# Layer-norm tail: how ScalarE produces the high half of the even column blocks, its instruction order, and the matching PE wait

A Trainium2 kernel in raw Bass, reviewed for correctness before it was run.

## The reference

~~~python
import math
import jax, jax.numpy as jnp
from jax import lax
import numpy as np
D_MODEL = 2048
BATCH = 1
SEQ = 256
DEPTH = 2
SB_HEADS = 8
SB_HEAD_DIM = 128
SB_WIDTH = SB_HEADS * SB_HEAD_DIM
QUERY_BLOCK = 128
SSM_WIDTH = D_MODEL // 4
SSM_GROUP = 16
SSM_GROUPS = SSM_WIDTH // SSM_GROUP
SSM_STATE = 64
SCAN_CHUNK = 128
DT_MIN = 1e-3
DT_MAX = 1e-1
MEM_TOKENS = 256
MEM_HEADS = 4
MEM_HEAD_DIM = 128
MEM_WIDTH = MEM_HEADS * MEM_HEAD_DIM
N_BRANCHES = 3
IN_WIDTH = 3 * SB_WIDTH + SSM_WIDTH + MEM_WIDTH + N_BRANCHES * D_MODEL
D_FF = ((8 * D_MODEL + 3 * 256 - 1) // (3 * 256)) * 256
DN_ALPHA = (2 * DEPTH) ** 0.25
DN_BETA = (8 * DEPTH) ** -0.25
LN_EPS = 1e-5
kernel_name = "hybrid_sb_s5_mem_deepnorm"
def _layer_norm(x, g, b):
    xf = x.astype(jnp.float32)
    mu = jnp.mean(xf, axis=-1, keepdims=True)
    var = jnp.mean(jnp.square(xf - mu), axis=-1, keepdims=True)
    return ((xf - mu) * lax.rsqrt(var + LN_EPS) * g + b).astype(x.dtype)
def _stick_breaking_attention(q, k, v):
    bsz, seq, heads, dh = q.shape
    scale = dh ** -0.5
    outs = []
    for i in range(seq // QUERY_BLOCK):
        q0 = i * QUERY_BLOCK
        k_end = q0 + QUERY_BLOCK
        z = jnp.einsum('bqhd,bkhd->bhqk', q[:, q0:k_end], k[:, :k_end]).astype(jnp.float32) * scale
        t_idx = q0 + jnp.arange(QUERY_BLOCK)
        s_idx = jnp.arange(k_end)
        causal = s_idx[None, :] < t_idx[:, None]
        log1m = jnp.where(causal, jax.nn.log_sigmoid(-z), 0.0)
        after = lax.cumsum(log1m, axis=3, reverse=True) - log1m
        logw = jnp.where(causal, jax.nn.log_sigmoid(z) + after, -jnp.inf)
        w = jnp.exp(logw).astype(v.dtype)
        outs.append(jnp.einsum('bhqk,bkhd->bqhd', w, v[:, :k_end]))
    return jnp.concatenate(outs, axis=1)
def _ssm_combine(left, right):
    a1, b1 = left
    a2, b2 = right
    return a1 * a2, a2 * b1 + b2
def _s5(u, lam_re, lam_im, log_dt, b_re, b_im, c_re, c_im, d_skip):
    f32 = jnp.float32
    bsz, seq, _ = u.shape
    uf = u.astype(f32)
    lam = lax.complex(lam_re.astype(f32), lam_im.astype(f32))
    dt = jnp.exp(log_dt.astype(f32))[:, None]
    lam_bar = jnp.exp(lam * dt)
    b_bar = ((lam_bar - 1.0) / lam)[..., None] * lax.complex(b_re.astype(f32), b_im.astype(f32))
    c = lax.complex(c_re.astype(f32), c_im.astype(f32))
    n_chunks = seq // SCAN_CHUNK
    u_chunks = uf.reshape(bsz, n_chunks, SCAN_CHUNK, SSM_GROUPS, SSM_GROUP).transpose(1, 0, 2, 3, 4)
    def chunk_step(h_prev, uc):
        bu = jnp.einsum('gpc,btgc->btgp', b_bar, uc.astype(jnp.complex64))
        a = jnp.broadcast_to(lam_bar, bu.shape)
        a_cum, h_loc = lax.associative_scan(_ssm_combine, (a, bu), axis=1)
        h_all = h_loc + a_cum * h_prev[:, None]
        y = jnp.real(jnp.einsum('gcp,btgp->btgc', c, h_all))
        return h_all[:, -1], y
    h0 = jnp.zeros((bsz, SSM_GROUPS, SSM_STATE), jnp.complex64)
    _, ys = lax.scan(chunk_step, h0, u_chunks)
    y = ys.transpose(1, 0, 2, 3, 4).reshape(bsz, seq, SSM_WIDTH)
    return y + d_skip.astype(f32) * uf
def _memory_attention(q, mem, w_kv):
    bsz, seq, _ = q.shape
    kv = jnp.einsum('bmd,de->bme', mem, w_kv)
    k, v = jnp.split(kv, 2, axis=-1)
    qh = q.reshape(bsz, seq, MEM_HEADS, MEM_HEAD_DIM)
    kh = k.reshape(bsz, MEM_TOKENS, MEM_HEADS, MEM_HEAD_DIM)
    vh = v.reshape(bsz, MEM_TOKENS, MEM_HEADS, MEM_HEAD_DIM)
    s = jnp.einsum('blhd,bmhd->bhlm', qh, kh).astype(jnp.float32) * (MEM_HEAD_DIM ** -0.5)
    p = jax.nn.softmax(s, axis=-1).astype(v.dtype)
    return jnp.einsum('bhlm,bmhd->blhd', p, vh).reshape(bsz, seq, MEM_WIDTH)
def setup_inputs(seed: int = 0) -> dict:
    key = jax.random.key(seed)
    ks = jax.random.split(key, 24)
    f32 = jnp.float32
    def nrm(k, shape, scale):
        return jax.random.normal(k, shape, f32) * scale
    n_idx = jnp.arange(SSM_STATE, dtype=f32)
    lam_im_base = jnp.broadcast_to(math.pi * n_idx, (DEPTH, SSM_GROUPS, SSM_STATE))
    return {
        "x": nrm(ks[0], (BATCH, SEQ, D_MODEL), 1.0),
        "mem": nrm(ks[1], (BATCH, MEM_TOKENS, D_MODEL), 1.0),
        "w_in": nrm(ks[2], (DEPTH, D_MODEL, IN_WIDTH), D_MODEL ** -0.5),
        "b_in": nrm(ks[3], (DEPTH, IN_WIDTH), 0.02),
        "sb_w_out": nrm(ks[4], (DEPTH, SB_WIDTH, D_MODEL), SB_WIDTH ** -0.5),
        "ssm_lambda_re": -0.5 + nrm(ks[5], (DEPTH, SSM_GROUPS, SSM_STATE), 0.01),
        "ssm_lambda_im": lam_im_base + nrm(ks[6], (DEPTH, SSM_GROUPS, SSM_STATE), 0.01),
        "ssm_log_dt": jax.random.uniform(ks[7], (DEPTH, SSM_GROUPS), f32, math.log(DT_MIN), math.log(DT_MAX)),
        "ssm_b_re": nrm(ks[8], (DEPTH, SSM_GROUPS, SSM_STATE, SSM_GROUP), (2 * SSM_GROUP) ** -0.5),
        "ssm_b_im": nrm(ks[9], (DEPTH, SSM_GROUPS, SSM_STATE, SSM_GROUP), (2 * SSM_GROUP) ** -0.5),
        "ssm_c_re": nrm(ks[10], (DEPTH, SSM_GROUPS, SSM_GROUP, SSM_STATE), (2 * SSM_STATE) ** -0.5),
        "ssm_c_im": nrm(ks[11], (DEPTH, SSM_GROUPS, SSM_GROUP, SSM_STATE), (2 * SSM_STATE) ** -0.5),
        "ssm_d": nrm(ks[12], (DEPTH, SSM_WIDTH), 1.0),
        "ssm_w_glu": nrm(ks[13], (DEPTH, SSM_WIDTH, 2 * SSM_WIDTH), SSM_WIDTH ** -0.5),
        "ssm_w_out": nrm(ks[14], (DEPTH, SSM_WIDTH, D_MODEL), SSM_WIDTH ** -0.5),
        "mem_w_kv": nrm(ks[15], (DEPTH, D_MODEL, 2 * MEM_WIDTH), D_MODEL ** -0.5),
        "mem_w_out": nrm(ks[16], (DEPTH, MEM_WIDTH, D_MODEL), MEM_WIDTH ** -0.5),
        "w_o": nrm(ks[17], (DEPTH, D_MODEL, D_MODEL), DN_BETA * D_MODEL ** -0.5),
        "ln1_g": 1.0 + nrm(ks[18], (DEPTH, D_MODEL), 0.02),
        "ln1_b": nrm(ks[19], (DEPTH, D_MODEL), 0.02),
        "ffn_w_gate_up": nrm(ks[20], (DEPTH, D_MODEL, 2 * D_FF), D_MODEL ** -0.5),
        "ffn_w_down": nrm(ks[21], (DEPTH, D_FF, D_MODEL), DN_BETA * D_FF ** -0.5),
        "ln2_g": 1.0 + nrm(ks[22], (DEPTH, D_MODEL), 0.02),
        "ln2_b": nrm(ks[23], (DEPTH, D_MODEL), 0.02),
    }
def reference(x, mem, w_in, b_in, sb_w_out, ssm_lambda_re, ssm_lambda_im, ssm_log_dt,
              ssm_b_re, ssm_b_im, ssm_c_re, ssm_c_im, ssm_d, ssm_w_glu, ssm_w_out,
              mem_w_kv, mem_w_out, w_o, ln1_g, ln1_b, ffn_w_gate_up, ffn_w_down,
              ln2_g, ln2_b):
    bsz, seq, _ = x.shape
    splits = [SB_WIDTH, 2 * SB_WIDTH, 3 * SB_WIDTH,
              3 * SB_WIDTH + SSM_WIDTH, 3 * SB_WIDTH + SSM_WIDTH + MEM_WIDTH]
    for l in range(DEPTH):
        proj = jnp.einsum('bld,de->ble', x, w_in[l]) + b_in[l]
        q_sb, k_sb, v_sb, u_ssm, q_mem, gate_logits = jnp.split(proj, splits, axis=-1)
        hs = (bsz, seq, SB_HEADS, SB_HEAD_DIM)
        sb = _stick_breaking_attention(q_sb.reshape(hs), k_sb.reshape(hs), v_sb.reshape(hs))
        p_sb = jnp.einsum('ble,ed->bld', sb.reshape(bsz, seq, SB_WIDTH), sb_w_out[l])
        y = _s5(u_ssm, ssm_lambda_re[l], ssm_lambda_im[l], ssm_log_dt[l], ssm_b_re[l], ssm_b_im[l],
                ssm_c_re[l], ssm_c_im[l], ssm_d[l])
        g = jax.nn.gelu(y).astype(x.dtype)
        glu_a, glu_b = jnp.split(jnp.einsum('ble,ef->blf', g, ssm_w_glu[l]), 2, axis=-1)
        p_ssm = jnp.einsum('ble,ed->bld', glu_a * jax.nn.sigmoid(glu_b), ssm_w_out[l])
        mm = _memory_attention(q_mem, mem, mem_w_kv[l])
        p_mem = jnp.einsum('ble,ed->bld', mm, mem_w_out[l])
        gates = jax.nn.sigmoid(gate_logits.astype(jnp.float32)).astype(x.dtype)
        gates = gates.reshape(bsz, seq, N_BRANCHES, D_MODEL)
        merged = gates[:, :, 0] * p_sb + gates[:, :, 1] * p_ssm + gates[:, :, 2] * p_mem
        mix_out = jnp.einsum('bld,de->ble', merged, w_o[l])
        x = _layer_norm(DN_ALPHA * x + mix_out, ln1_g[l], ln1_b[l])
        gate_up = jnp.einsum('bld,df->blf', x, ffn_w_gate_up[l])
        f_gate, f_up = jnp.split(gate_up, 2, axis=-1)
        ffn_out = jnp.einsum('blf,fd->bld', jax.nn.silu(f_gate) * f_up, ffn_w_down[l])
        x = _layer_norm(DN_ALPHA * x + ffn_out, ln2_g[l], ln2_b[l])
    return x
_drawn_inputs = setup_inputs
def setup_inputs(seed=0):
    import zlib
    import numpy as np
    out = dict(_drawn_inputs(seed))
    spreads = {}
    factors = {'b_in': 8.0,
     'ssm_lambda_re': 64.0,
     'ssm_lambda_im': 64.0,
     'ssm_log_dt': 64.0,
     'ssm_b_re': 64.0,
     'ssm_b_im': 64.0,
     'ssm_c_re': 64.0,
     'ssm_c_im': 64.0}
    for name, (base, spread) in spreads.items():
        noise = np.random.default_rng([zlib.crc32(name.encode()), seed]).standard_normal(out[name].shape)
        drawn = base * np.exp(spread * noise) if base else spread * noise
        out[name] = __import__('jax').numpy.asarray(drawn.astype(out[name].dtype))
    for name, factor in factors.items():
        out[name] = (out[name] * factor).astype(out[name].dtype)
    return out
~~~

## The kernel before

This version passed the check below.

Parts that the change does not touch are left out, as marked.

~~~python
from contextlib import ExitStack
import numpy as np
import concourse.bass as bass
from concourse import mybir
F32 = mybir.dt.float32
F32R = mybir.dt.float32r
BF16 = mybir.dt.bfloat16
I32 = mybir.dt.int32
ACT = mybir.ActivationFunctionType
ALU = mybir.AluOpType
AX_X = mybir.AxisListType.X
P = 128
T = 256
TT = T // P
D = 2048
KD = D // P
DEPTH = 2
HEADS = 8
SBW = HEADS * P
SSMW = 512
GROUPS = 32
STATE = 64
GC = 16
MEMW = 512
IN_W = 3 * SBW + SSMW + MEMW + 3 * D
D_FF = 5632
SCALE = float(P) ** -0.5
ALPHA = float((2 * DEPTH) ** 0.25)
EPS = 1e-5
CHUNK = 2048
HALF = CHUNK // 2
RAWS = 4
HLS = 4
PHASES = {
# ... lines 35 to 42 left out
ORDER = ["U", "BR", "BL", "GLU", "G", "WO", "FF"]
TILES = {"U": 4, "BR": 10, "BL": 6, "GLU": 14, "G": 6, "WO": 0, "FF": 4}
# ... lines 45 to 50 left out
CH_BASE, CH_LAYER = _bases({ph: len(PHASES[ph][1]) for ph in ORDER})
TILE_BASE, TILE_LAYER = _bases(TILES)
FILL_BASE = {s: _bases({ph: sum(d for q, d in zip(*PHASES[ph][1:]) if q == s) for ph in ORDER})
             for s in range(RAWS)}
CH_ALL = DEPTH * CH_LAYER
# ... lines 56 to 75 left out
HALF_CREDIT = HLS
TILE_CREDIT = 2
LN_STEPS = 14
SUMS_WO, SUMS_FF = 6, 4
SUMS_LAYER = SUMS_WO + 11 * SUMS_FF + 2
GATES = ((0, 0, 0), (1, 2, 4), (2, 3, 5))
PAIR_BANK = (4, 6, 0, 2)
SCAN_STEPS = 10
CENTRES = (0, 128, 512, 1024, 1536, 2048)
GLU_BANK = {3: 2, 4: 3, 5: 4, 6: 7, 7: 2, 8: 3, 9: 4, 10: 7}
INIT_SPLITS = {3: (0,), 4: (1,), 8: (2,), 12: (3,), 16: (4,), 20: (5,), 24: (6,), 28: (7,), 30: (8,), 31: (9,)}
NORM_SPLITS = {2: (6,), 6: (7,), 10: (8,), 14: (9,)}
def trunk(nc, x, mem, w_in, b_in, sb_w_out, lam_re_d, lam_im_d, log_dt_d, b_re_d, b_im_d, c_re_d,
# ... lines 89 to 91 left out
    with ctx:
        def sb(name, shape, dt=F32, stack=ctx):
            return stack.enter_context(nc.sbuf_tensor(name, shape, dt))
        def sem(name):
            return ctx.enter_context(nc.semaphore(name))
        memT_save = nc.dram_tensor("memT_save", (P, KD * 2 * T), F32, kind="Internal").ap()
        tab_save = nc.dram_tensor("tab_save", (DEPTH * 4, P, 4 * P), F32, kind="Internal").ap()
        raw = sb("raw", [P, RAWS, CHUNK])
        hi = sb("hi", [P, HLS, HALF], F32R)
        lo = sb("lo", [P, HLS, HALF], F32R)
        xs = sb("xs", [P, KD, 2 * T], F32R)
        mT = sb("mT", [P, KD, 2 * T], F32R)
        rows = sb("rows", [P, TT, D])
# ... lines 105 to 181 left out
        region = ExitStack()
        xf = sb("xf", [P, 4, T], stack=region)
        region.close()
        hold_c = sb("hold_c", [P, 5120])
# ... lines 186 to 203 left out
        banks = ctx.enter_context(nc.psum_tensor("banks", [P, 8, 512], F32))
        bank = [banks[:, b, :] for b in range(8)]
        BU, Z, S, VO, Y = (bank[2], bank[3], bank[4], bank[6]), bank[4], bank[5], bank[6], bank[7]
        U_BANK = ((6, 7, 4, 5), (4, 5, 6, 7))
# ... lines 208 to 233 left out
        gate_th, merge_step, merge_hi, merge_lo = (sem("gate_th"), sem("merge_step"), sem("merge_hi"),
                                                   sem("merge_lo"))
        stats_done, ln_step, norm_done, ln_T = sem("stats_done"), sem("ln_step"), sem("norm_done"), sem("ln_T")
        aff_dve, aff_act, xs_hi, xs_lo = sem("aff_dve"), sem("aff_act"), sem("xs_hi"), sem("xs_lo")
        norm_act, sum_tail = sem("norm_act"), sem("sum_tail")
        gbh_in, resid_step, resid_done = sem("gbh_in"), sem("resid_step"), sem("resid_done")
# ... lines 240 to 245 left out
        def glu_pair(t):
            return (bran[:, 2, :], part[:]) if t % 2 else (bran[:, 0, :], bran[:, 1, :])
        def norm_cols(l, which, k):
            if which == 0:
                return par[:, l, 80 + k:81 + k], par[:, l, 96 + k:97 + k]
# ... lines 251 to 259 left out
        MAGIC = 12582912.0
# ... lines 261 to 291 left out
        PE_PIECES = [(0, 0, 4), (0, 1, 5), (0, 2, 6), (0, 3, 7), (1, 0, 0), (1, 1, 1)]
        DVE_PIECES = [(1, 2), (1, 3)]
# ... lines 294 to 538 left out
        def _(act):
            def hi_half(ph, l, i, c, h):
# ... lines 541 to 545 left out
                act.activation(hi[:, hl_slot(ph, c, h), :],
                               raw[:, slot, h * HALF:(h + 1) * HALF], ACT.Copy).then_inc(hi_ready, 1)
            def split_next(ph, l, i, c):
                nxt = next_chunk(ph, l, i, c)
                for h in range(2):
                    if nxt[3] == 0:
# ... lines 552 to 556 left out
                        act.activation(hi[:, hl_slot(ph, c + 1, h), :], raw[:, slot, h * HALF:(h + 1) * HALF],
                                       ACT.Copy).then_inc(hi_ready, 1)
                    else:
                        hi_half(ph, l, i, c + 1, h)
            def first_half(ph, l, i, k, src, ready, bias=None, scale=1.0):
                t = tile_no(ph, l, i, k)
                act.wait_ge(half_done, ready)
                act.wait_ge(tile_out, t + 1)
                if bias is None:
                    ins = act.activation(tmp[:, k % 2, :], src[:, 0:T], ACT.Copy, scale=scale)
                else:
                    ins = act.activation(tmp[:, k % 2, :], src[:, 0:T], ACT.Identity, bias=bias, scale=scale)
                ins.then_inc(first_out, 1)
            def done(ph, l, i, c, h=1):
                return chunk_no(ph, l, i, c) * 2 + (h + 1 + HALF_CREDIT)
            act.wait_ge(masks, 8)
            act.activation(ident_r[:], ident[:], ACT.Copy).then_inc(consts, 1)
            act.activation(ident_b[:], ident[:], ACT.Copy).then_inc(consts, 1)
            for l in range(DEPTH):
                for src, at, n in ((b_in[l], 0, 80), (ln1_g[l], 80, 16), (ln1_b[l], 96, 16),
# ... lines 577 to 586 left out
            def branch_half(l, h):
                slot = PHASES["BR"][1][0]
                if h == 0:
                    act.wait_ge(raw_full[slot], filled("BR", l, 0, 0))
                act.wait_ge(half_done, chunk_no("BR", l, 0, 0) * 2 + (h + 1))
                act.activation(hi[:, hl_slot("BR", 0, h), :], raw[:, slot, h * HALF:(h + 1) * HALF], ACT.Copy
                               ).then_inc(hi_ready, 1)
            for k in range(2 * KD):
                dst = xs if k < KD else mT
                act.wait_ge(init_T, k + 1)
                act.activation(dst[:, k % KD, 0:T], bank[k % 4][:, 0:T], ACT.Copy).then_inc(init_hi, 1)
                for j in INIT_SPLITS.get(k, ()):
                    early_half(j)
                if k == 13:
                    act.wait_ge(par_T, 1)
                    act.activation(par[:, 0:2, 0:116],
                                   bank[7][:, 0:2 * P].rearrange("p (a c) -> p a c", a=2)[:, :, 0:116], ACT.Copy
                                   ).then_inc(par_out, 1)
                    act.activation(par[:, 2, 0:64], bank[7][:, 2 * P:2 * P + 64], ACT.Copy).then_inc(par_out, 1)
            def c_blocks(q0, q1):
                act.wait_ge(odd_step, 4)
                act.wait_ge(bc_in[0], 16 * 4)
                if q1 > 4:
                    act.wait_ge(bc_in[1], 16 * 4)
                for r in range(2):
                    for g2 in range(2):
                        which = 2 * r + (1 - g2)
                        act.activation(c_blk[:, r, q0:q1, 64 * g2:64 * g2 + 64], c_nat[:, r, q0:q1], ACT.Identity,
                                       bias=0.0, scale=odd[:, which:which + 1]).then_inc(c_out, 1)
            def b_blocks(j0, j1):
                act.wait_ge(setup, 2)
                if j0 == 0:
                    act.wait_ge(bar_first, 6)
                else:
                    act.wait_ge(bar_rest, 6)
                for r in range(2):
                    for g2 in range(2):
                        v = b_blk[64 * g2:64 * g2 + 64, r].rearrange("p q (j c) -> p (q j) c", c=32)
                        act.activation(v[:, j0:j1, GC * g2:GC * g2 + GC], b_bar[64 * g2:64 * g2 + 64, 2 * r, j0:j1],
                                       ACT.Copy).then_inc(blk_out, 1)
            c_blocks(0, 1)
            act.wait_ge(init_lo, 2 * KD)
            act.dma_start(memT_save, mT[:].rearrange("p k t -> p (k t)").bitcast(F32)).then_inc(memT_saved, 16)
            def load_tables(n, a, full):
                act.dma_start(tab[:, 2 * a:2 * a + 2].rearrange("p a c -> p (a c)"),
                              tab_save.rearrange("q p c -> p q c")[:, bass.ds(n, 1), 2 * a * P:(2 * a + 2) * P]
                              ).then_inc(full, 16)
            def norm(l, which):
                v = 2 * l + which
                ph, i, c = ("U", 0, 0) if which else ("FF", 0, 0)
                def centre(q):
                    y = rows[:, 1, CENTRES[q]:CENTRES[q + 1]]
                    if q == 0:
                        act.wait_ge(ln_step, LN_STEPS * (v + 1))
                    act.activation(y, y, ACT.Identity, bias=rv[:, 4, 1:2], scale=rv[:, 1, 1:2]).then_inc(norm_act, 1)
                def affine(k):
                    g, b = norm_cols(l, which, k)
                    act.wait_ge(ln_T, 16 * v + k + 1)
                    if k >= 4:
                        act.wait_ge(xs_lo, 16 * v + k - 3)
                    act.activation(xf[:, k % 4, :], bank[k % 4][:, 0:T], ACT.Identity, bias=b, scale=g
                                   ).then_inc(aff_act, 1)
                def hi_part(k):
                    if k % 2:
                        act.wait_ge(aff_act, 8 * v + k // 2 + 1)
                    else:
                        act.wait_ge(aff_dve, 8 * v + k // 2 + 1)
                    act.activation(xs[:, k, 0:T], xf[:, k % 4, :], ACT.Copy).then_inc(xs_hi, 1)
                split_next(ph, l + which, i, c)
                if which:
                    for h in range(2):
                        hi_half("U", l + 1, 0, 2, h)
                centre(0)
                centre(1)
                centre(2)
                hi_part(0)
                for k in range(0, KD, 2):
                    affine(k + 1)
                    if k:
                        hi_part(k)
                    hi_part(k + 1)
                    if k in (2, 4):
                        centre(2 + k // 2)
                    if k in (10, 14) and not which:
                        hi_half("FF", l, 0, 2, (k - 10) // 4)
                    if which:
                        for j in NORM_SPLITS.get(k, ()):
                            if j < 8:
                                hi_half("U", l + 1, 0, j // 2, j % 2)
                            else:
                                branch_half(l + 1, j % 2)
            for l in range(DEPTH):
                for k, col in enumerate((None, None, bias_col(l, 24), bias_col(l, 28))):
                    first_half("U", l, 0, k, bank[U_BANK[l][k]], done("U", l, 0, 1 if l and k < 2 else 3), col)
                    if l == 0 and k == 1:
                        b_blocks(0, 4)
                def table(q):
                    act.wait_ge(tab_T, q + 1)
                    if q == 0:
                        act.activation(tab[:].rearrange("p a c -> p (a c)"), bank[2][:, :], ACT.Copy).then_inc(tab_out, 1)
                        return
                    s = (q - 1) % 5
                    if q > 5:
                        act.wait_ge(tab_saved[s], 16)
                    act.activation(stage[:, s, :], bank[2 + q % 2][:, :], ACT.Copy).then_inc(tab_out, 1)
                    act.wait_ge(tab_out, q + 1)
                    act.dma_start(tab_save[q], stage[:, s, :]).then_inc(tab_saved[s], 16)
                def branch_turn(ph, i, turn, first=False):
                    n = turn + 4 * l
                    last = ph == "BL"
                    def split(c):
                        split_next(ph, l, i, c)
                    def tile(c, bias_tile=None, scale=1.0, bias=None):
                        if bias is None and bias_tile is not None:
                            bias = bias_col(l, bias_tile)
                        first_half(ph, l, i, c, bank[c % 2], done(ph, l, i, c), bias, scale)
                    def copy_bu(j):
                        act.wait_ge(bu_done, n * 4 + (j + 1))
                        act.wait_ge(y_done, n * 4 + (j + 1))
                        act.activation(scan[:, j],
                                       BU[j][:, :].rearrange("p (r t) -> p r t", r=2), ACT.Copy
                                       ).then_inc(bu_copied, 1)
                    def softplus(e):
                        act.wait_ge(z_done, n * 2 + (e + 2))
                        act.wait_ge(sp_step, n * 4 + (2 * e + 1))
                        act.activation(soft[:], Z[:, 0:384], ACT.Abs).then_inc(soft_act, 1)
                        act.wait_ge(soft_act, n * 6 + (3 * e + 1))
                        act.activation(soft[:], soft[:], ACT.Exp, scale=-1.0).then_inc(soft_act, 1)
                        act.wait_ge(soft_act, n * 6 + (3 * e + 2))
                        act.activation(soft[:], soft[:], ACT.Ln, bias=1.0).then_inc(soft_act, 1)
                    def weights(e):
                        act.wait_ge(tri_done, n * 2 + (e + 2))
                        act.wait_ge(attn_done, n * 3 + (3 + e))
                        act.activation(w_t[:], Z[:, 0:384], ACT.Exp).then_inc(w_ready, 1)
                    def copy_v(k, src, dst, freed):
                        act.wait_ge(vt_done, n * 3 + (k + 4))
                        act.wait_ge(attn_done, n * 3 + freed)
                        act.activation(dst[:].rearrange("p a c -> p (a c)"), src[:, 0:T], ACT.Copy
                                       ).then_inc(v_copied, 1)
                    def out_hi(k, src, dst):
                        act.wait_ge(attn_done, n * 3 + (k + 4))
                        act.activation(dst, src[:, T:2 * T], ACT.Copy).then_inc(o_hi, 1)
                    split(0)
                    if first:
                        table(0)
                    else:
                        act.wait_ge(y_done, n * 4 + 4)
# ... lines 734 to 736 left out
                    if first:
                        act.wait_ge(setup, F_STEPS + DEPTH)
                    tile(0, scale=SCALE, bias=qb_s[:, l, bass.ds(turn * 2, 1)])
                    split(1)
                    copy_bu(2)
                    copy_bu(3)
                    act.wait_ge(gelu_step, n * 5 + 4)
                    act.activation(gel_y[:], u_f[:], ACT.Identity, bias=0.0, scale=bias_col(l, turn + 112)
                                   ).then_inc(du_done, 1)
                    if not first and not (last and l == DEPTH - 1):
                        act.wait_ge(bu_done, n * 4 + 4)
                        load_tables(n + 1, 0, tab_b_full)
                    for t in range(TT):
                        act.wait_ge(sm_step, n * 5 + 7)
                        act.wait_ge(pt_done, n + 1)
                        act.activation(prob[:, t, :], S[:, t * T:(t + 1) * T], ACT.Exp, bias=sm[:, 2 + t:3 + t],
                                       scale=SCALE, accum_out=sm[:, 4 + t:5 + t]).then_inc(p_exp, 1)
                    tile(1, turn * 2 + 8)
# ... lines 755 to 758 left out
                    for t in range(TT):
                        act.activation(prob[:, t, :], prob[:, t, :], ACT.Copy, scale=sm[:, 6 + t:7 + t]
                                       ).then_inc(sm_step, 1)
                    if first:
# ... lines 763 to 774 left out
                    act.wait_ge(attn_done, n * 3 + 2)
                    act.activation(probT[:].rearrange("p a c -> p (a c)"), S[:, :], ACT.Copy).then_inc(pt_copied, 1)
                    tile(3, scale=SCALE, bias=qb_s[:, l, bass.ds(turn * 2 + 1, 1)])
                    if first:
                        table(5)
# ... lines 780 to 821 left out
                    act.wait_ge(gelu_step, n * 5 + 9)
                    act.activation(gT[:, bass.ds(turn, 1), 0:T], gel_t[:], ACT.Copy, scale=0.5).then_inc(gelu_act, 1)
                    if not last:
                        tile(9, turn + 29)
# ... lines 826 to 843 left out
                def glu_high(t):
                    act.wait_ge(glu_m, 4 * l + t + 1)
                    act.activation(ssmT[:, t, 0:T], glu_pair(t)[0], ACT.Copy, scale=0.5).then_inc(glu_hi, 1)
                glu_first(0)
                gate_tanh(2, "GLU", 0, 2)
# ... lines 849 to 880 left out
                def ffn_turn(i, first, last):
                    n = i + 11 * l
                    for c in range(12):
# ... lines 884 to 891 left out
                        if c < 8 and c % 2:
# ... lines 893 to 895 left out
                            act.wait_ge(tile_out, tile_no("FF", l, i, q) + 1)
                            act.activation(pt[:, q % 2], banks[:, PAIR_BANK[q]:PAIR_BANK[q] + 2, 0:T], ACT.Copy
                                           ).then_inc(first_out, 1)
                            if q % 2 == 0:
                                act.wait_ge(tile_out, tile_no("FF", l, i, q) + (1 + TILE_CREDIT))
                                act.activation(th[:], gg[:], ACT.Tanh, scale=0.5).then_inc(ffn_th, 1)
                            else:
                                act.wait_ge(ffn_step, n * 4 + (2 * a + 2 + 2))
                                act.activation(hT[:, 2 * a:2 * a + 2, 0:T], hh[:], ACT.Copy).then_inc(ffn_hi, 1)
                ffn_turn(0, True, False)
                with act.Fori(1, 10) as i:
# ... lines 907 to 911 left out
            for m in range(TT):
                act.activation(diag[:, m, :], ident[:], ACT.Copy, scale=rv[:, 1, m:m + 1]).then_inc(diag_ready, 1)
            for j, (m, c, b) in enumerate(PE_PIECES):
                act.wait_ge(pe_affine, j + 1)
                act.activation(piece(rows, m, c), bank[b], ACT.Copy).then_inc(act_affine, 1)
        @block.vector
        def _(dve):
# ... lines 919 to 976 left out
            for k in range(2 * KD):
                dst = xs if k < KD else mT
                dve.wait_ge(init_hi, k + 1)
                dve.tensor_tensor(dst[:, k % KD, T:2 * T], bank[k % 4][:, 0:T],
# ... lines 981 to 997 left out
            def norm(l, which):
# ... lines 999 to 1036 left out
                nxt = next_chunk(ph, l + which, i, c)
                def centre(q):
                    y = rows[:, 0, CENTRES[q]:CENTRES[q + 1]]
                    dve.tensor_scalar(y, y, mv[:, 0, 0:1], rv[:, 1, 0:1], ALU.subtract, ALU.mult).then_inc(norm_done, 1)
                def affine(k):
                    g, b = norm_cols(l, which, k)
                    dve.wait_ge(ln_T, 16 * v + k + 1)
                    if k >= 4:
                        dve.wait_ge(xs_lo, 16 * v + k - 3)
                    dve.tensor_scalar(xf[:, k % 4, :], bank[k % 4][:, 0:T], g, b, ALU.mult, ALU.add
                                      ).then_inc(aff_dve, 1)
                def lo_part(k):
                    dve.wait_ge(xs_hi, 16 * v + k + 1)
                    dve.tensor_tensor(xs[:, k, T:2 * T], xf[:, k % 4, :], xs[:, k, 0:T].bitcast(F32), ALU.subtract
                                      ).then_inc(xs_lo, 1)
                def split(h):
# ... lines 1053 to 1056 left out
                def second_pair(h):
                    lo_half(PHASES["FF"][1][2], hl_slot("FF", 2, h), h, chunk_no("FF", l, 0, 2) * 2 + h)
                centre(0)
                centre(1)
                affine(0)
                if which:
                    weight_half(l + 1, 4)
                centre(2)
                for k in range(2, KD, 2):
                    affine(k)
                    lo_part(k - 2)
                    lo_part(k - 1)
                    if k < 6:
                        centre(2 + k // 2)
                    if k == 4 and not which:
                        split(0)
# ... lines 1073 to 1086 left out
            def residual(v, q):
                y = rows[:, :, 512 * q:512 * q + 512]
                c = 512 * (q % 2)
                dve.wait_ge(ln_T, 16 * v + 16)
                dve.wait_ge(gbh_in, 64 * v + 32 * (q // 2 + 1))
                dve.scalar_tensor_tensor(out=y, in0=y, scalar=ALPHA,
# ... lines 1093 to 1121 left out
            for l in range(DEPTH):
# ... lines 1123 to 1131 left out
                def branch_turn(ph, i, turn, first=False):
# ... lines 1133 to 1138 left out
                    def scan_states(pair, first, last_):
                        def steps(e):
                            X = scan[:, 2 * pair + e]
# ... lines 1142 to 1172 left out
                    def softplus(e):
                        dve.wait_ge(soft_act, n * 6 + (3 * e + 3))
                        dve.wait_ge(tri_done, n * 2 + (e + 1))
                        dve.scalar_tensor_tensor(out=sp_t[:], in0=Z[:, 0:384], scalar=0.0, in1=soft[:],
                                                 op0=ALU.max, op1=ALU.add).then_inc(sp_step, 2)
                    def out_lo(k, src, dst, hi_part):
                        dve.wait_ge(o_hi, n * 3 + (k + 1))
                        dve.tensor_tensor(dst, src[:, T:2 * T], hi_part.bitcast(F32), ALU.subtract).then_inc(o_lo, 1)
                    def part_of(t, k, lo_side):
                        return t[:, bass.ds(k, 1), T:2 * T] if lo_side else t[:, bass.ds(k, 1), 0:T]
# ... lines 1183 to 1415 left out
        def _(pe):
# ... lines 1417 to 1447 left out
                s = hl_slot(ph, c, h)
                pe.wait_ge(lo_ready, chunk_no(ph, l, i, c) * 2 + (h + 1 + HALF_CREDIT))
                for m in range(TT):
                    for j in range(2):
                        ins = block_terms(src, k, m, s, j, bank[base + 2 * m + j], first, last)
                ins.then_inc(half_done, 1)
            def block_tail(ph, l, i, c, src, k, base, first):
                pe.wait_ge(lo_ready, chunk_no(ph, l, i, c) * 2 + (2 + HALF_CREDIT))
                for m in range(TT):
                    for j in range(2):
                        for h in range(2):
                            ins = block_terms(src, k + h, m, hl_slot(ph, c, h), j, bank[base + 2 * m + j],
                                              first and h == 0, h == 1)
                            if m == 1 and j == 1 and h == 0:
                                ins.then_inc(half_done, 1)
                        if m == 1 and j == 1:
                            ins.then_inc(half_done, 1)
                        else:
                            ins.then_inc(sum_tail, 1)
            pe.wait_ge(masks, 8)
            pe.wait_ge(ssm_in, 48)
            pe.wait_ge(setup, 1)
            for a in range(3):
                ins = pe.transpose(bank[7][:, 32 * a:32 * a + 32], ssm_nat[0:GROUPS, a, :], ident[0:GROUPS, 0:GROUPS])
            ins.then_inc(ssm_T, 1)
            def early_turn(k):
                src = rows if k < KD else mem_rows
                if k < KD and k % 4 == 0:
                    pe.wait_ge(x_in[k // 4], 16)
                if k >= KD and k % 8 == 0:
                    pe.wait_ge(mem_in[(k - KD) // 8], 16)
                if k >= 4:
                    pe.wait_ge(init_lo, k - 3)
                for m in range(TT):
                    ins = pe.transpose(bank[k % 4][:, m * P:(m + 1) * P],
                                       src[:, m, (k % KD) * P:(k % KD + 1) * P], ident[:])
                ins.then_inc(init_T, 1)
            for k in range(4):
                early_turn(k)
            for k in range(2 * KD):
                if k + 4 < 2 * KD:
                    early_turn(k + 4)
                pe.wait_ge(init_lo, k + 1)
                if k == KD:
                    pe.wait_ge(par_out, 2)
                kk = k % KD
                pair_k("U", 0, 0, k // 8, kk, 4 if k < KD else 6, kk == KD - 1, xs if k < KD else mT)
                if k == 11:
                    pe.wait_ge(par_in, 16 * 12)
                    pe.wait_ge(ssm_out, 1)
                    for a, n in ((0, 116), (1, 116), (2, 64)):
                        ins = pe.transpose(bank[7][:, a * P:a * P + n], par_nat[0:n, a, :], ident[0:n, 0:n])
                    ins.then_inc(par_T, 1)
            pe.wait_ge(consts, 2)
            def norm(l, which, step):
                v = 2 * l + which
                def turn(k):
                    ready = 1 if k == 0 else 2 + k // 4
                    pe.wait_ge(norm_done, 5 * v + ready)
                    pe.wait_ge(norm_act, 5 * v + ready)
                    if k >= 4:
                        if k % 2:
                            pe.wait_ge(aff_act, 8 * v + (k - 4) // 2 + 1)
                        else:
                            pe.wait_ge(aff_dve, 8 * v + (k - 4) // 2 + 1)
                    for m in range(TT):
                        ins = pe.transpose(bank[k % 4][:, m * P:(m + 1) * P],
                                           rows[:, m, k * P:(k + 1) * P], ident[:])
                    ins.then_inc(ln_T, 1)
                if which:
                    for k in range(KD):
                        if k == 14:
                            for k2 in range(4):
                                turn(k2)
                        pair_k("U", l + 1, 0, k // 8, k, 4, k == KD - 1, mT)
                else:
                    for k in range(4):
                        turn(k)
                for k in range(KD):
                    if k + 4 < KD and (k or which):
                        turn(k + 4)
                    pe.wait_ge(xs_lo, 16 * v + k + 1)
                    step(k)
                    if k == 0 and not which:
                        turn(4)
            for l in range(DEPTH):
                if l:
                    def first_state(k):
                        pair_k("U", l, 0, 2 + k // 8, k, 6, k == KD - 1, xs)
                    pe.wait_ge(memT_full, 16 * l)
                    norm(l - 1, 1, first_state)
                def table(q):
                    if q == 0:
                        pe.wait_ge(blk_out, 4)
                        pe.wait_ge(c_out, 4)
                    else:
                        pe.wait_ge(tab_out, q - 1)
                        pe.wait_ge(blk_out, 8)
                        pe.wait_ge(c_out, 8)
                    for r in range(4):
                        src = (b_blk, c_blk)[r // 2][:, r % 2, q, :]
                        ins = pe.transpose(bank[2 + q % 2][:, r * P:(r + 1) * P], src, ident[:])
                    ins.then_inc(tab_T, 1)
                def branch_turn(ph, i, turn, first=False):
                    n = turn + 4 * l
                    last = ph == "BL"
                    def half(c, x_t, h):
                        if h == 0:
                            pe.wait_ge(tile_out, tile_no(ph, l, i, c) + 1)
                        product(ph, l, i, c, h, bank[c % 2], x_t, 8 * h, h == 0, h == 1)
                    def gemm(c, x_t):
                        half(c, x_t, 0)
                        half(c, x_t, 1)
                    def got(c):
                        pe.wait_ge(tile_out, tile_no(ph, l, i, c) + (1 + TILE_CREDIT))
                    def state_inputs():
                        pe.wait_ge(bu_copied, n * 4 + 2)
                        pe.wait_ge(w_ready, n * 2 + 1)
                        pe.wait_ge(pt_copied, n + 1)
                        pe.wait_ge(o_lo, n * 3 + 1)
                        for a in range(2):
                            for j in range(4):
                                r = slice(32 * j, 32 * j + 32)
                                ins = pe.matmul(BU[j][:, a * T:(a + 1) * T], tab[r, a, :], u_f[r, :],
                                                start=True, stop=True, tile_position=(32 * j, 0))
                                if a == 1:
                                    ins.then_inc(bu_done, 1)
                    def state_outputs():
                        pe.wait_ge(ks_step, n * (12 * SCAN_STEPS) + (12 * SCAN_STEPS + 1))
                        pe.wait_ge(gelu_step, n * 5 + 1)
                        for a in range(2):
# ... lines 1579 to 1611 left out
                    def first_table(q):
                        if first:
                            if q == 1:
                                pe.wait_ge(bu_copied, n * 4 + 4)
                            table(q)
                    half(0, xs, 0)
                    first_table(0)
                    if first:
                        half(0, xs, 1)
                        pe.wait_ge(tab_out, 1)
                    else:
# ... lines 1623 to 1625 left out
                    if not first:
                        half(0, xs, 1)
                    got(-1)
                    for t in range(TT):
                        ins = pe.matmul(S[:, t * T:(t + 1) * T], qm_f[:, t * P:(t + 1) * P], km_f[:], start=True,
                                        stop=True)
                    ins.then_inc(s_done, 1)
                    gemm(1, xs)
                    gemm(2, xs)
                    first_table(1)
                    first_table(2)
# ... lines 1637 to 1644 left out
                    ins.then_inc(pt_done, 1)
                    half(3, xs, 0)
                    first_table(3)
                    first_table(4)
                    half(3, xs, 1)
                    first_table(5)
                    first_table(6)
                    got(2)
                    v_turn(0, v_f, VO)
                    tri(0)
                    half(4, xs, 0)
                    first_table(7)
                    half(4, xs, 1)
                    attend(0)
                    pe.wait_ge(pt_copied, n + 2)
                    v_turn(1, vm_f, S)
                    gemm(5, xs)
                    pe.wait_ge(v_copied, n * 3 + 3)
                    for mt in range(2):
# ... lines 1664 to 1667 left out
                    if last:
                        pe.wait_ge(tile_out, tile_no("GLU", l, 0, 0) + 1)
                        for h in range(2):
                            product("GLU", l, 0, 0, h, bank[0], xs, 8 * h, h == 0, h == 1)
                    else:
                        gemm(6, mT)
# ... lines 1674 to 1677 left out
                    if last:
                        pe.wait_ge(tile_out, tile_no("GLU", l, 0, 1) + 1)
                        for h in range(2):
                            product("GLU", l, 0, 1, h, bank[1], xs, 8 * h, h == 0, h == 1)
                    else:
                        gemm(7, mT)
                    attend(1)
                    if last:
                        pe.wait_ge(tile_out, tile_no("GLU", l, 0, 0) + 1 + TILE_CREDIT)
                        product("GLU", l, 0, 2, 0, bank[0], xs, 0, True, False)
                    else:
                        gemm(8, xs)
                        half(9, xs, 0)
                    if last:
                        product("GLU", l, 0, 2, 1, bank[0], xs, 8, False, True)
                    if not first:
                        pe.wait_ge(tab_c_full, n * 16)
                    state_outputs()
                    if not last:
                        half(9, xs, 1)
                if l == 0:
                    branch_turn("BR", 0, 0, True)
# ... lines 1700 to 1749 left out
                with pe.Fori(0, 15) as i:
                    def gate_product(c, k):
                        pe.wait_ge(tile_out, tile_no("G", l, i, k) - 1)
                        for h in range(2):
                            product("G", l, i, c, h, bank[k], xs, 8 * h, h == 0, h == 1)
                    gate_product(0, 0)
                    branch_products("G", i, 1, 1)
# ... lines 1757 to 1769 left out
                def ffn_pair(i, q):
                    for k in range(KD):
                        pair_k("FF", l, i, 2 * q + k // 8, k, PAIR_BANK[q], k == KD - 1, xs)
                def ffn_down(i, last):
                    n = i + 11 * l
# ... lines 1775 to 1784 left out
                def first_pair(k):
                    if k == 0:
                        pe.wait_ge(rows_out, sums_no("FF", l, 0, 0))
                    pair_k("FF", l, 0, k // 8, k, PAIR_BANK[0], k == KD - 1, xs)
                pe.wait_ge(rows_out, sums_no("WO", l, 1, 0))
                for k in range(24):
                    pe.matmul(bank[0], ident_r[:], xs[:, k % KD, :], start=True, stop=True)
                norm(l, 0, first_pair)
                for q in range(1, 4):
# ... lines 1794 to 1814 left out
ANGLE_STEPS = 25
DT_STEPS = 39
F_STEPS = 52
SETUP_STEPS = 97
_INS = ["x", "mem", "w_in", "b_in", "sb_w_out", "ssm_lambda_re", "ssm_lambda_im", "ssm_log_dt", "ssm_b_re",
        "ssm_b_im", "ssm_c_re", "ssm_c_im", "ssm_d", "ssm_w_glu", "ssm_w_out", "mem_w_kv", "mem_w_out", "w_o",
        "ln1_g", "ln1_b", "ffn_w_gate_up", "ffn_w_down", "ln2_g", "ln2_b"]
def kernel(**inputs):
# ... lines 1823 to 1826 left out
    for name in _INS:
        a = np.ascontiguousarray(inputs[name])
        arrays[f"in_{name}"] = a
        args.append(nc.dram_tensor(f"in_{name}", a.shape, mybir.dt.from_np(a.dtype), kind="ExternalInput").ap())
    out = nc.dram_tensor("out_x", (1, T, D), F32, kind="ExternalOutput").ap()
# ... lines 1832 to 1835 left out
~~~

## The change

The change shortens the chain that turns each transposed, normalised block into the high and low f32r parts in `xs`. For even blocks ScalarE no longer waits for VectorE's affine result in `xf`. It applies gain and bias straight from the PSUM bank while rounding into `xs[:, k, 0:T]`, and VectorE still forms `xf` for the low part. `centre(2)` moves behind the first pair of blocks so that the first matmuls can start sooner, and PE gains a wait on `xs_hi` before it reuses an even bank.

~~~diff
--- before.py
+++ after.py
@@ -648,24 +648,26 @@
                                    ).then_inc(aff_act, 1)
                 def hi_part(k):
                     if k % 2:
                         act.wait_ge(aff_act, 8 * v + k // 2 + 1)
+                        act.activation(xs[:, k, 0:T], xf[:, k % 4, :], ACT.Copy).then_inc(xs_hi, 1)
                     else:
-                        act.wait_ge(aff_dve, 8 * v + k // 2 + 1)
-                    act.activation(xs[:, k, 0:T], xf[:, k % 4, :], ACT.Copy).then_inc(xs_hi, 1)
+                        g, b = norm_cols(l, which, k)
+                        act.wait_ge(ln_T, 16 * v + k + 1)
+                        act.activation(xs[:, k, 0:T], bank[k % 4][:, 0:T], ACT.Identity, bias=b, scale=g
+                                       ).then_inc(xs_hi, 1)
                 split_next(ph, l + which, i, c)
                 if which:
                     for h in range(2):
                         hi_half("U", l + 1, 0, 2, h)
                 centre(0)
                 centre(1)
-                centre(2)
-                hi_part(0)
                 for k in range(0, KD, 2):
+                    hi_part(k)
                     affine(k + 1)
-                    if k:
-                        hi_part(k)
                     hi_part(k + 1)
+                    if k == 0:
+                        centre(2)
                     if k in (2, 4):
                         centre(2 + k // 2)
                     if k in (10, 14) and not which:
                         hi_half("FF", l, 0, 2, (k - 10) // 4)
@@ -1509,8 +1511,9 @@
                         if k % 2:
                             pe.wait_ge(aff_act, 8 * v + (k - 4) // 2 + 1)
                         else:
                             pe.wait_ge(aff_dve, 8 * v + (k - 4) // 2 + 1)
+                            pe.wait_ge(xs_hi, 16 * v + k - 3)
                     for m in range(TT):
                         ins = pe.transpose(bank[k % 4][:, m * P:(m + 1) * P],
                                            rows[:, m, k * P:(k + 1) * P], ident[:])
                     ins.then_inc(ln_T, 1)
~~~

## The check

The check is the build for the chip, then a run in the instruction-level simulator with its race detector on. The run must end, and the outputs must be finite and agree with the reference within bounds. The ways it can end:

A. it passes
B. a data race: two accesses to the same memory (SBUF, PSUM or DRAM) that nothing orders, a PSUM bank conflict among them
C. a semaphore race: a wait that different increments can meet, or an increment or clear that is not ordered with a wait and can change what the wait sees
D. deadlock or hang: instructions wait on each other for ever, whether the build finds the cycle, the simulator stops, or the run times out
E. NaN or inf turns up in an output or on the way
F. wrong values: finite, but they differ from the reference by more than the check allows
G. a read of memory that was never written or still holds another tile's data, or an access out of bounds
H. the build refuses the kernel: no space, an operand or instruction that the hardware rules do not allow, or a check of the builder such as low-precision accumulation
I. the chip stops the program with an error

## The review, before the run

**Even banks, two readers (doubtful).** For even k, VectorE's `affine(k)` and ScalarE's new `hi_part(k)` both wait on `ln_T >= 16*v + k + 1`. Both then read `bank[k % 4][:, 0:T]` over all 128 partitions.
- Nothing orders one read against the other. At k = 0 both engines can be released by the same increment of `ln_T`.
- The old code kept the engines on different banks, VectorE on even blocks and ScalarE on odd ones.
- The Trainium skill's PSUM page says that two engines on one bank and quadrant at once collide, two reads included. This is an unordered bank conflict.

**VectorE's own `xf` (doubtful).** `lo_part(k)` reads `xf[:, k % 4, :]`, which VectorE's `affine(k)` wrote, and its only wait is `xs_hi >= 16*v + k + 1`.
- Before, that wait carried the order. ScalarE waited on `aff_dve` before incrementing `xs_hi`, so the affine had completed. The new even branch drops that wait, so `xs_hi` proves nothing about `affine(k)`.
- k = 0: the VectorE order is `affine(0)`, a possible `weight_half`, `centre(2)`, `affine(2)`, `lo_part(0)`. `affine(2)` waits only on `ln_T` 16v+3, and PE turns 0 to 3 do not wait on `aff_dve`. No path leads from completion of `affine(0)` to `lo_part(0)`.
- k = 2 to 12: `affine(k+2)` waits for `xs_lo >= 16*v + k - 1`. That is `lo_part(k-2)`, issued after `affine(k)`, so in-order completion covers these blocks.
- k = 14: no later affine exists, so this block appears exposed as well. The end of that loop is not shown.
- Same-engine order is not taken for granted in this kernel. ScalarE waits on its own `soft_act` between the softplus steps and on its own `aff_act` before the odd `hi_part`. The skill's VectorE page also says the drain is not a visibility fence.

**PE reuse of banks: safe.** Turn k overwrites the bank of block k-4. `xs_hi >= 16*v + k - 3` is exactly the increment of `hi_part(k-4)`, and `aff_dve` covers VectorE's read. Odd blocks still use `aff_act`. After the norm, `xs_lo` 16v+16 implies that every `xs_hi` has fired.

**Counts: safe.** `xs_hi` still rises 16 times per norm in order 0 to 15. `aff_act` and `aff_dve` still rise 8 times each, and `norm_act` rises 5 times.

**Deadlock: none found.** Turns 0 to 3 need only centres 0 and 1. Turn 4 needs `norm_act` 5v+3, and `centre(2)` is issued after `hi_part(1)`, before ScalarE waits for `ln_T` 16v+5. Turns 8 and 12 need centres 3 and 4, issued after iterations 2 and 4. `affine(5)` needs `xs_lo` 16v+2, which VectorE supplies in its k = 2 iteration.

**`xs` overwrite: safe.** PE's earlier reads of `xs`, the 24 identity matmuls among them, precede turn 0 in PE order. `hi_part(k)` still follows `ln_T`.

**Numerics: safe.** The two engines may round the affine differently, but the low part is `xf` minus the stored high part. The pair therefore still represents `xf`.

**Build: safe.** Identity with column scale and bias from PSUM is already used by the odd `affine`, and an f32r output into `xs` is not new.

The least trustworthy place is the even branch of `hi_part`. Replacing the `aff_dve` wait with `ln_T` both creates a concurrent bank read and removes the edge that protected `lo_part(0)`. Both faults are of the same class.

A 17%, B 76%, C 2%, D 2%, E 0.5%, F 1%, G 0.5%, H 0.5%, I 0.5%.

Forecast: B

## The result

The version failed with a data race.

~~~text
PsumBankConflict: PSUM bank conflict (core 0): Activation READ(banks) and the earlier DVE READ(banks) both use PSUM bank 0, partitions 0-31, and nothing orders them: the earlier instruction is DVE instruction #1128 and engine Activation is only synchronized with DVE instructions through #1126. Two engines may not access one 2048-byte PSUM bank within the same 32-partition quadrant at the same time, reads included and whether or not their bytes overlap (here partitions 0-127 on DVE and 0-127 on Activation): the bank is one single-ported RAM per partition and the hardware does not arbitrate. On trn2 the NEFF runs to completion and NRT reports TRAINIUM_NC_ERROR_TYPE_PSUM_COLLISION (NRT_EXEC_COMPLETED_WITH_ERR, code 1004), a colliding read can return corrupted data and a colliding Activation or DVE write is mostly dropped; measured for every pairing of a PE write, an Activation read or write and a DVE read or write in one block, clean across quadrants and across banks. Order the two with a semaphore wait, or put them on different banks. (neuron-cc's scheduler fences such pairs, in a pass concourse does not run; Tile serializes the accesses to each PSUM bank.)
Prior Instruction I-6221 : DVE TensorScalarPtr wait:S[ln_T]>=1 out=[dt.float32@xf_set:[[1024, 128], [1, 256]]] in=[dt.float32@banks_set:[[4096, 128], [1, 256]], dt.float32@par_set+80:[[384, 128], [1, 1]], dt.float32@par_set+96:[[384, 128], [1, 1]]] op0=AluOpType.mult reverse0=False op1=AluOpType.add reverse1=False apply_transpose=False is_tensor_scalar_addr=False is_scalar_tensor_tensor=False is_tensor_tensor_scan=False negate_second_output=False  update:S[aff_dve]++1
Current Instruction I-2563 : ACT Activation wait:S[ln_T]>=1 out=[dt.float32r@xs_set:[[8192, 128], [1, 256]]] in=[dt.float32@banks_set:[[4096, 128], [1, 256]], dt.float32@par_set+96:[[384, 128], [1, 1]], dt.float32@par_set+80:[[384, 128], [1, 1]], 0] func=ActivationFunctionType.Identity  update:S[xs_hi]++1
~~~

## Why

**The fault.** The new even branch of ScalarE's `hi_part` reads PSUM where the old one read SBUF:

- `act.wait_ge(ln_T, 16 * v + k + 1)`
- `act.activation(xs[:, k, 0:T], bank[k % 4][:, 0:T], ACT.Identity, bias=b, scale=g`

VectorE's `affine(k)` also handles even k. It waits with `dve.wait_ge(ln_T, 16 * v + k + 1)` and reads the same `bank[k % 4][:, 0:T]`. One increment of `ln_T` releases both engines, and no printed line makes either wait for the other. The old branch had `act.wait_ge(aff_dve, 8 * v + k // 2 + 1)` and read `xf`, so within `norm` ScalarE read no even bank.

**Which trip.** Both instructions in the message wait for `S[ln_T]>=1`. Since 16·v + k + 1 = 1 only for v = 0 and k = 0, this is the first norm and its first block.
- The earlier instruction updates `aff_dve` and is VectorE's `affine(0)`.
- The later one writes `xs`, updates `xs_hi`, and is ScalarE's `hi_part(0)`.
- Both read bank 0 on 128 partitions.

**Why "only through #1126".** VectorE issues `centre(0)`, `centre(1)`, `affine(0)` in a row. If `affine(0)` is #1128, `centre(0)` is #1126. PE's turn 0 waits for `norm_done` at 5·v + 1, which is `centre(0)`, and its transposes then raise `ln_T`. On the printed lines that path is the furthest ScalarE has learnt of VectorE's progress, so #1127 and #1128 lie beyond it.

**The rest of the change.** The new PE line `pe.wait_ge(xs_hi, 16 * v + k - 3)` orders PE's next write to the bank after ScalarE's read. It is correct and needed while ScalarE reads the bank, but it says nothing about VectorE against ScalarE. Moving `centre(2)` and taking `hi_part(0)` into the loop are not the cause.

**Repair (none shown; not run).** The smallest one restores `act.wait_ge(aff_dve, 8 * v + k // 2 + 1)` in the even branch, before the activation.
- ScalarE's bank read then starts after VectorE's read has completed, which is a real ordering and not a silenced check.
- `xs_hi` again implies that `affine(k)` has finished, so `lo_part(k)` may read `xf` on that wait.
- The printed lines show no cycle. `affine(0)` needs only turn 0. A later `affine(k)` needs `lo_part(k-4)`, which needs `hi_part(k-4)`, an earlier ScalarE instruction.
- The new PE wait must stay.

The price is that ScalarE waits for VectorE on even blocks again, which gives up the overlap the change was after. Restoring the old even branch, with its read of `xf`, would instead remove the second reader of the bank (not run).

Making VectorE wait for `xs_hi` before `affine(k)` would order the bank reads too. It would leave VectorE's read of `xf` in `lo_part(0)` without a completed-write edge, so it is the weaker choice (not run).

**Not settled.** The run stopped at the first pair. By reading, the same pair is unordered at each of the 8 even blocks in the three transposing norms, but only the first was reported. The missing `xf` edge at `lo_part(0)`, and probably at k = 14, was never reached; other VectorE instructions stand between the write and the read there, and no run shows a stale read. No run shows whether the detector would report it.

## On a chip

Yes, it can do harm. The Trainium skill's PSUM page, like the tool message, says that a VectorE read and a ScalarE read on one bank and quadrant at the same time raise the collision error (1004) and can return wrong data. Both engines are released by the same `ln_T` increment, so overlap is plausible, but whether it happens in a given execution depends on timing and nothing shown measures it.

## The review in hindsight

The review named the fault and forecast the right letter. The deciding step was to write down the waits of both readers of an even bank side by side: "VectorE's `affine(k)` and ScalarE's new `hi_part(k)` both wait on `ln_T >= 16*v + k + 1`". It followed this with "Nothing orders one read against the other", and treated two reads as a conflict instead of dismissing them. Its example, k = 0, is the pair the tool reported.

The second suspicion, the lost edge in front of `lo_part(0)`, comes from the same removed wait. It is consistent with the code but was not reached, so the result neither confirms nor refutes it. The lines it cleared, such as the PE bank reuse and the increment counts, are not contradicted by the message.

## What to carry to other kernels

When a change makes an engine read PSUM where it used to read an SBUF copy, list every other engine that reads or writes that bank and look for a wait between each pair. Two engines' reads of one bank and quadrant, released by one semaphore increment with nothing else ordering them, are a bank conflict as much as a write and a read. When a wait is removed, ask which other orderings it carried: here the `aff_dve` wait also let `xs_hi` stand for the completed write of `xf`. A new wait on the bank's writer, such as the one on PE, does not order the two readers against each other.
